# A change to a kernel

A Trainium2 kernel in raw Bass. Each change is traced through the code before it is run; then its result is given, and at the end why.

## The inputs

From the reference program:

~~~python
D_MODEL = 1024
BATCH = 1
SEQ = 256
DEPTH = 2
N_EVEN = (DEPTH + 1) // 2
N_ODD = DEPTH // 2
D_FF = 2816
NORM_EPS = 1e-6
ATTN_HEADS = 8
HEAD_DIM = 64
ATTN_WIDTH = ATTN_HEADS * HEAD_DIM
ROT_DIM = HEAD_DIM // 4
ROPE_THETA = 500000.0
MOBA_BLOCK = 256
MOBA_TOPK = 3
MOBA_Q_CHUNK = 32
LRU_WIDTH = 512
LRU_HEADS = 8
LRU_HEAD_DIM = LRU_WIDTH // LRU_HEADS
LRU_CONV = 4
LRU_C = 8.0
AB_IN = 3 * ATTN_WIDTH + 2 * LRU_WIDTH
AB_OUT = ATTN_WIDTH + LRU_WIDTH
SC_WIDTH = D_MODEL
SC_CONV = 3
D_MIX = D_MODEL
S5_WIDTH = D_MIX // 2
S5_GROUP_CH = 16
S5_GROUPS = S5_WIDTH // S5_GROUP_CH
S5_STATE = 64
S5_CHUNK = 128
GLA_WIDTH = D_MIX - S5_WIDTH
GLA_HEADS = 4
GLA_DK = GLA_WIDTH // 2
GLA_HEAD_K = GLA_DK // GLA_HEADS
GLA_HEAD_V = GLA_WIDTH // GLA_HEADS
GLA_GATE_RANK = 16
GLA_GATE_TAU = 16.0
GLA_CHUNK = 64
IN_SPLITS = (S5_WIDTH, S5_WIDTH + GLA_DK, S5_WIDTH + 2 * GLA_DK, S5_WIDTH + 2 * GLA_DK + GLA_WIDTH, S5_WIDTH + 2 * GLA_DK + 2 * GLA_WIDTH)
N_EXPERTS = 8
def setup_inputs(seed=0):
    out = dict(first_inputs(seed))
    for name, value in second_inputs(seed + 1).items():
        if name != "x":
            out[name + "_2"] = value
    return out
def setup_inputs(seed=0):
    import zlib
    import numpy as np
    out = dict(_drawn_inputs(seed))
    spreads = {}
    factors = {'lru_gate_a_b': 7.186,
     'lru_gate_x_b': 7.593,
     'mod_b_2': 3.749,
     's5_lam_re_2': 64.0,
     's5_lam_im_2': 29.344,
     's5_log_dt_2': 32.472,
     's5_b_re_2': 33.512,
     's5_b_im_2': 43.824,
     's5_c_re_2': 46.816,
     's5_c_im_2': 40.544,
     's5_b_glu_2': 51.32,
     'gla_b_alpha_2': 8.0,
     'gla_head_gain_2': 5.431,
     'moe_b_router_2': 4.804,
     'ln_ffn_b_2': 3.464}
    for name, (base, spread) in spreads.items():
        noise = np.random.default_rng([zlib.crc32(name.encode()), seed]).standard_normal(out[name].shape)
        drawn = base * np.exp(spread * noise) if base else spread * noise
        out[name] = jnp.asarray(drawn.astype(out[name].dtype))
    for name, factor in factors.items():
        out[name] = (out[name] * factor).astype(out[name].dtype)
    return out
~~~

## The kernel

This version passes the check below. Parts that the changes do not touch are left out, as marked.

~~~python
from contextlib import ExitStack
import numpy as np
import concourse.bass as bass
from concourse import mybir
F32 = mybir.dt.float32
F32R = mybir.dt.float32r
I32 = mybir.dt.int32
ALU = mybir.AluOpType
ACT = mybir.ActivationFunctionType
AX = mybir.AxisListType
P = 128
S = 256
NT = S // P
D = 1024
KD = D // P
FF1, FF2 = 2816, 3584
NF1, NF2 = FF1 // P, FF2 // P
HD = 64
NH = 8
NE = 8
BLK = 1024
EPS = 1e-6
LN_EPS = 1e-5
ALPHA = 4.0 ** 0.25
LRU_C = 8.0
TWO_PI = (6.28125, 0.0019350051879882812, 3.0199159819567e-07)
LEVELS = (64, 32, 16, 8, 4, 2, 1)
SUBS = [("ffn", NF1), ("ab", 10), ("ffn", NF1), ("ffn", NF1), ("c", 11), ("ffn", NF1),
        ("mix2", 10), ("ffn", NF2), ("mix2", 10), ("moe", NE * NF2)]
START = [0]
for _, n in SUBS:
    START.append(START[-1] + n)
NU = START[-1] + 1
FSTART = [0]
for kind, n in SUBS:
    FSTART.append(FSTART[-1] + (n if kind in ("ffn", "moe") else 0))
COLS = {}
_at = 0
for name, n in [("c", KD), ("norm_pre", 6 * KD), ("conv_w", 16), ("conv_b", 4), ("ga_b", 4),
                ("gx_b", 4), ("lam", 4), ("c_conv", 3 * KD), ("mod_b", 96), ("s5_d", 8),
                ("glu_b", 8), ("alpha_b", 4), ("re", 32), ("im", 32), ("ldt", 32)]:
    COLS[name] = (_at, n)
    _at += n
NCOL = _at
CONST = {}
# ... lines 46 to 50 left out
NCONST = _at
class Chain:
    def __init__(self, eng, sem):
        self.eng, self.sem, self.n, self.reg = eng, sem, 0, 0
    def link(self, ins):
        self.n += 1
        ins.then_inc(self.sem, 1)
        self.eng.wait_ge(self.sem, self.reg + self.n)
def ge(eng, sm, n, dyn=0):
    if not isinstance(dyn, int):
        eng.wait_ge(sm, dyn + n)
    elif n + dyn > 0:
        eng.wait_ge(sm, n + dyn)
def program(nc, A, out):
    with ExitStack() as ctx:
        def sb(name, shape, dt=F32):
            return ctx.enter_context(nc.sbuf_tensor(name, shape, dt))
        def sem(name):
            return ctx.enter_context(nc.semaphore(name))
# ... lines 70 to 75 left out
        X = sb("residual", [P, NT, D])
        XH, XL = sb("xT_hi", [P, KD, S], F32R), sb("xT_lo", [P, KD, S], F32R)
        MH, ML = sb("mixT_hi", [P, KD, S], F32R), sb("mixT_lo", [P, KD, S], F32R)
        ROW = sb("rows", [P, 3 * D])
        cst = sb("const", [P, NCONST])
        col = sb("cols", [P, NCOL])
        HH = [sb(f"h_hi{i}", [P, S], F32R) for i in range(2)]
        HL = [sb(f"h_lo{i}", [P, S], F32R) for i in range(2)]
        modT = sb("modT", [P, 96])
        small = sb("small", [P, 256])
        s5p = sb("s5p", [P, 27, 32])
        s5i = sb("s5i", [P, 32], I32)
        wau = sb("w_alpha", [16, S])
        RW = sb("router_w", [P, KD, NE])
        scr = sb("scratch", [P, 16384])
        PA = ctx.enter_context(nc.psum_tensor("acc", [P, 4, 512], F32))
        PB = ctx.enter_context(nc.psum_tensor("work", [P, 4, 512], F32))
        def C(name, i=0, n=1):
            return col[:, COLS[name][0] + i:COLS[name][0] + i + n]
        def K(name):
            return cst[:, CONST[name][0]:CONST[name][0] + CONST[name][1]]
        ident = K("ident")
        ones, eps_rms, eps_ln = (small[:, i:i + 1] for i in range(3))
        ss, rs, mu, nmu = (small[:, 8 + 2 * i:10 + 2 * i] for i in range(4))
        lru_k, lru_t = small[:, 16:20], [small[:, 20 + 4 * i:24 + 4 * i] for i in range(5)]
        c_act = small[:, 40:48]
        smax, nmax, ssum, srec = (small[:, 48 + 4 * i:52 + 4 * i] for i in range(4))
        gss, grs = small[:, 64:72], small[:, 72:80]
        rt = [small[:, 80 + 16 * i:96 + 16 * i].rearrange("p (t e) -> p t e", t=NT) for i in range(8)]
        rt1 = [small[:, 208 + 2 * i:210 + 2 * i] for i in range(6)]
        def view(at, n):
            return scr[:, at:at + n]
        XN = view(0, 2048).rearrange("p (t d) -> p t d", t=NT)
        XTF = view(2048, 2048).rearrange("p (k s) -> p k s", k=KD)
        TMP = view(2048, 2048).rearrange("p (t d) -> p t d", t=NT)
        SG = [view(4096 + 256 * i, 256) for i in range(2)]
        HF = [view(4608 + 256 * i, 256) for i in range(2)]
        ACC = view(5120, 2048).rearrange("p (t d) -> p t d", t=NT)
        JUNK = view(7168, 1024)
        E = view(8192, 8192).rearrange("p (c t s) -> p c t s", c=2, t=16)
        ET = view(5120, 2048)
        MACC = view(8192, 4096)
        MW = [view(12288 + 1024 * i, 1024) for i in range(3)]
        QK = view(0, 2048).rearrange("p (k s) -> p k s", k=8)
        LX = view(2048, 1040).rearrange("p (k s) -> p k s", k=4)
        LG, VA = view(3088, 1024), view(4112, 1024).rearrange("p (t d) -> p t d", t=NT)
        PR = [view(5136 + 384 * i, 384) for i in range(2)]
        PT = [view(5904 + 384 * i, 384) for i in range(2)]
        XC, RR, II, AA, TH, UU = (view(6672 + 1024 * i, 1024) for i in range(6))
        ROT = view(12816, 2048).rearrange("p (k s) -> p k s", k=8)
        LGW = ROW[:, 1024:2048].rearrange("p (g t m) -> p g t m", g=2, t=4)
        CXT = [view(256 * i, 256) for i in range(2)]
        CM = [view(512 + 258 * i, 258) for i in range(2)]
        CY = [view(1100 + 256 * i, 256) for i in range(2)]
        UT = view(0, 1024).rearrange("p (k s) -> p k s", k=4)
        QG, KG = view(1024, 512), view(1536, 512)
        AL = view(2048, 256)
        VG = view(2304, 1024).rearrange("p (t d) -> p t d", t=NT)
        GO = view(3328, 1024).rearrange("p (t d) -> p t d", t=NT)
        BT, DF, QS, KS = (view(4352 + 512 * i, 512) for i in range(4))
        MT = view(6400, 1024)
        LT = view(7424, 512)
        GJ = view(7936, 128)
        SC = ROW[:, 0:1536].rearrange("p (w h i) -> p w h i", w=3, h=4)
        OG = ROW[:, 1536:2560].rearrange("p (t d) -> p t d", t=NT)
        HG = ROW[:, 2560:3072]
        SBM = [view(1024 + 512 * i, 512).rearrange("p (c t m) -> p c t m", c=2, t=2) for i in range(2)]
        W = view(2048, 1024).rearrange("p (c t s) -> p c t s", c=2, t=2)
        PP = [view(3072 + 512 * i, 512) for i in range(4)]
        YT = view(5120, 1024).rearrange("p (k s) -> p k s", k=4)
        CRAW = view(6144, 1024).rearrange("p (c t h) -> p c t h", c=2, t=16)
        CS = ROW[:, 0:1536].rearrange("p (c t h) -> p c t h", c=3, t=16)
        GL = view(2048, 1024).rearrange("p (k s) -> p k s", k=4)
        cols_in, consts_in, x_in, router_in = (sem(n) for n in ("cols_in", "consts_in", "x_in", "router_in"))
        gain_in, lruw_in, ln_in, headgain_in, alphaw_in = (
            sem(n) for n in ("gain_in", "lruw_in", "ln_in", "headgain_in", "alphaw_in"))
        s5b_in, s5c_in = [sem(f"s5b_in{i}") for i in range(2)], sem("s5c_in")
        gu_landed = [sem(f"gu_landed{i}") for i in range(2)]
        d_landed = [sem(f"d_landed{i}") for i in range(2)]
        gu_hi, d_hi, gu_lo, d_lo = sem("gu_hi"), sem("d_hi"), sem("gu_lo"), sem("d_lo")
        gu_used, d_used = sem("gu_used"), sem("d_used")
        dve_step, pool_step = sem("dve_step"), sem("pool_step")
        small_ready, c_act_done = sem("small_ready"), sem("c_act_done")
        par_exp, par_angle, par_trig, par_ready = (sem("par_" + n) for n in ("exp", "angle", "trig", "ready"))
        mod_in = [sem(f"mod_in{i}") for i in range(3)]
        mod_term, mod_sums, mod_cols, mod_ready = (sem("mod_" + n) for n in ("term", "sums", "cols", "ready"))
        silu_done, h_ready = sem("silu_done"), sem("h_ready")
        sq_done, root_done, x_done, mean_done = (sem(n) for n in ("sq_done", "root_done", "x_done", "mean_done"))
        xn_done, xt_ps, xt_f, xt_h, xt_l = (sem(n) for n in ("xn_done", "xt_ps", "xt_f", "xt_h", "xt_l"))
        t_evac = sem("t_evac")
        mix_h, mix_l = sem("mix_h"), sem("mix_l")
        gt_ps = sem("gt_ps")
        a = {n: sem("ab_" + n) for n in (
            "v_sb", "rot", "roped", "scores", "masked", "nmax", "exp", "probs", "pT", "pT_sb", "av",
            "conv", "gates", "sig", "la", "ea", "neg", "root", "rec", "gelu")}
        c_x, c_y = sem("c_x_copied"), sem("c_y")
        g = {n: sem("gla_" + n) for n in (
            "vg_sb", "z", "zabs", "zexp", "diff", "exp", "qks", "scores", "masked", "o", "sq",
            "root", "gout", "og", "oT")}
        s = {n: sem("s5_" + n) for n in (
            "table", "c_ready", "bu", "bu_used", "prod", "y", "ysum", "gelu", "yh", "yl", "sig", "gated")}
        logits, route_d, route_e, moe_acc, out_done = (
            sem(n) for n in ("logits", "route_d", "route_e", "moe_acc", "out_done"))
        T_OF = {"ab": 16, "mix2": 9}
        TSTART = [0]
        for kind, _ in SUBS:
            TSTART.append(TSTART[-1] + T_OF.get(kind, 0))
        MIXES = {"ab": 5, "c": 8, "mix2": 3}
        MSTART = [0]
        for kind, _ in SUBS:
            MSTART.append(MSTART[-1] + MIXES.get(kind, 0))
        MOD_AT = [0, 2, 3]
        MOD_START = [START[b] for b in MOD_AT]
        SECOND = 6
        def tile2(x):
            return x.rearrange("p a b -> p (a b)")
        def c_bank(n, i):
            return (PA if n % 2 else PB)[:, i, 0:S]
        block = ctx.enter_context(nc.Block())
        @block.sync
        def _(sp):
            sp.dma_start(col[:, :], A["cols"]).then_inc(cols_in, 16)
            sp.dma_start(cst[:, :], A["consts"]).then_inc(consts_in, 16)
            def load(n, dyn=0):
                k = n % 2
                ge(sp, gu_lo, n - 1, dyn)
                sp.dma_start(raw_gu[k][:, :], A["w_gu"][dyn + n]).then_inc(gu_landed[k], 16)
                ge(sp, d_lo, n - 1, dyn)
                sp.dma_start(raw_d[k][:, :], A["w_d"][dyn + n]).then_inc(d_landed[k], 16)
            sp.dma_start(X[:, :, :], A["x"].rearrange("(t p) d -> p t d", p=P)).then_inc(x_in, 16)
# ... lines 206 to 216 left out
        def _(act):
            def hi_gu(n, dyn=0):
                k = n % 2
                act.wait_ge(gu_landed[k], dyn * 8 + 16 * (n // 2 + 1))
                ge(act, gu_used, n - 1, dyn)
                act.activation(wh_gu[k][:, :, :, :].rearrange("p a k n -> p (a k n)"), raw_gu[k][:, :],
                               ACT.Copy).then_inc(gu_hi, 1)
            def hi_d(n, dyn=0):
                k = n % 2
                act.wait_ge(d_landed[k], dyn * 8 + 16 * (n // 2 + 1))
                ge(act, d_used, n - 1, dyn)
                act.activation(wh_d[k][:, :], raw_d[k][:, :], ACT.Copy).then_inc(d_hi, 1)
            def hi(n, dyn=0):
                hi_gu(n, dyn)
                hi_d(n, dyn)
            sums = [0]
            def squares(t, src, bias=None):
                ge(act, sq_done, sums[0])
                act.activation(JUNK, src, ACT.Square, accum_out=ss[:, t:t + 1],
                               **({} if bias is None else {"bias": bias})).then_inc(sq_done, 1)
                sums[0] += 1
            def root(eps):
                act.wait_ge(sq_done, sums[0])
                act.activation(rs, ss, ACT.Sqrt, bias=eps, scale=1.0 / D).then_inc(root_done, 1)
            def pre(b):
# ... lines 242 to 253 left out
            def post(b):
                if b < SECOND:
                    act.wait_ge(d_used, START[b + 1])
                    for t in range(NT):
                        squares(t, tile2(PA[:, 2 * t:2 * t + 2, :]))
                    root(eps_rms)
                else:
                    act.wait_ge(mean_done, b - SECOND + 1)
                    for t in range(NT):
                        squares(t, TMP[:, t, :], nmu[:, t:t + 1])
                    root(eps_ln)
            def ffn(n0, dyn, nf):
                def steps(at):
                    for n in (n0, n0 + 1):
                        hi_gu(n + 1, at)
                        ge(act, gu_used, n + 1, at)
                        act.activation(SG[n % 2], PB[:, n % 2, 0:S], ACT.Silu).then_inc(silu_done, 1)
                        hi_d(n + 1, at)
                if n0 == 0:
                    steps(0)
                with act.Fori(1 if n0 == 0 else 0, nf // 2) as j:
                    steps(dyn + j * 2)
            def mix_hi(dst, src):
                act.activation(dst, src, ACT.Copy).then_inc(mix_h, 1)
            def ab(b):
                U = START[b]
                for u in range(7):
                    hi(U + u + 1)
                for h in range(NH):
                    act.wait_ge(a["nmax"], h + 1)
                    for q, (at, n) in enumerate(((0, P), (P, S))):
                        m = 2 * (h % 2) + q
                        act.activation(PR[h % 2][:, at:at + n], PR[h % 2][:, at:at + n], ACT.Exp,
                                       bias=nmax[:, m:m + 1], accum_out=ssum[:, m:m + 1]).then_inc(a["exp"], 1)
                    act.wait_ge(a["pT"], h + 1)
# ... lines 289 to 307 left out
            def cmix(b):
                U = START[b]
                for n in range(8):
                    hi(U + n + 1)
                    act.wait_ge(d_used, U + n + 1)
                    act.activation(CXT[n % 2], c_bank(n, 2), ACT.Copy).then_inc(c_x, 1)
                    act.wait_ge(c_y, n + 1)
                    mix_hi(MH[:, n, :], CY[n % 2])
                for u in range(8, 11):
                    hi(U + u + 1)
            def mix2(b):
# ... lines 319 to 329 left out
                for t in range(NT):
                    for h in range(4):
                        ge(act, g["sq"], 8 * n + 4 * t + h)
                        act.activation(GJ, PB[:, t, h * P:(h + 1) * P], ACT.Square,
                                       accum_out=gss[:, 4 * t + h:4 * t + h + 1]).then_inc(g["sq"], 1)
# ... lines 335 to 352 left out
            def moe(b):
                act.wait_ge(route_d, 1)
                act.activation(rt1[3], rt1[2], ACT.Exp).then_inc(route_e, 1)
                with act.Fori(0, NE) as e:
                    ffn(START[b], e * NF2, NF2)
# ... lines 358 to 383 left out
        def _(dve):
            chain = Chain(dve, dve_step)
            link = chain.link
            TT, TS, STT = dve.tensor_tensor, dve.tensor_scalar, dve.scalar_tensor_tensor
            def lo_gu(n, dyn=0):
                k = n % 2
                ge(dve, gu_hi, n + 1, dyn)
                wh, wl = (w[k][:, :, :, :].rearrange("p a k n -> p (a k n)") for w in (wh_gu, wl_gu))
                TT(wl, raw_gu[k][:, :], wh.bitcast(F32), ALU.subtract).then_inc(gu_lo, 1)
            def lo_d(n, dyn=0):
                k = n % 2
                ge(dve, d_hi, n + 1, dyn)
                TT(wl_d[k][:, :], raw_d[k][:, :], wh_d[k][:, :].bitcast(F32), ALU.subtract).then_inc(d_lo, 1)
            def lo(n, dyn=0):
                lo_gu(n, dyn)
                lo_d(n, dyn)
            def parameters():
# ... lines 401 to 404 left out
                def q(i):
                    return s5p[:, i, :]
# ... lines 407 to 409 left out
                link(TT(q(2), im, q(0), ALU.mult))
                link(TS(s5i[:, :], q(2), 1.0 / (2 * np.pi), None, ALU.mult))
                link(dve.tensor_copy(q(3), s5i[:, :]))
                link(STT(q(4), q(3), -TWO_PI[0], q(2), ALU.mult, ALU.add))
                link(STT(q(4), q(3), -TWO_PI[1], q(4), ALU.mult, ALU.add))
                link(STT(q(4), q(3), -TWO_PI[2], q(4), ALU.mult, ALU.add))
                link(TS(q(5), q(4), 3.1415925, -3.1415925, ALU.min, ALU.max))
                link(STT(q(7), q(5), -1.0, q(5), ALU.mult, ALU.max))
                link(TS(lru_t[1], lru_t[0], 1.0, None, ALU.add))
                TS(q(6), q(7), -1.0, float(np.pi / 2), ALU.mult, ALU.add).then_inc(par_angle, 1)
                dve.wait_ge(par_trig, 6)
                link(STT(q(13), q(8), 1.0, q(9), ALU.add, ALU.mult))
                link(TS(q(14), q(13), 1.0, None, ALU.add))
                TT(q(15), q(13), q(11), ALU.mult)
                link(TT(q(16), q(12), q(12), ALU.mult))
# ... lines 425 to 430 left out
                TT(q(21), q(17), re, ALU.mult)
                TT(q(22), q(18), im, ALU.mult)
                TT(q(23), q(18), re, ALU.mult)
                link(TT(q(24), q(17), im, ALU.mult))
                link(TT(q(21), q(21), q(22), ALU.add))
                link(TT(q(23), q(23), q(24), ALU.subtract))
                link(TT(q(25), q(21), q(20), ALU.mult))
                link(TT(q(26), q(23), q(20), ALU.mult))
                e_, w_, ln_, one_, d_ = lru_t
                link(TS(d_, w_, -1.0, None, ALU.add))
                link(TS(one_, d_, 0.0, None, ALU.is_equal))
                link(TT(d_, d_, one_, ALU.add))
                link(dve.reciprocal(d_, d_))
                link(TT(ln_, ln_, one_, ALU.add))
                link(TT(d_, d_, ln_, ALU.mult))
                link(TT(d_, d_, e_, ALU.mult))
                TS(lru_k, d_, -LRU_C, None, ALU.mult).then_inc(par_ready, 1)
            def modulation(i):
                v = slice(32 * i, 32 * i + 32)
                dve.wait_ge(mod_cols, i + 1)
                TT(modT[:, v], PB[:, 2, 0:32], C("mod_b", 32 * i, 32), ALU.add).then_inc(mod_ready, 1)
                if i == 2:
                    dve.wait_ge(mod_ready, 3)
                    for at in (8, 32, 56, 80):
                        last = TS(modT[:, at:at + 8], modT[:, at:at + 8], 1.0, None, ALU.add)
                    last.then_inc(mod_ready, 1)
                    dve.wait_ge(mod_ready, 4)
            roots = [0]
            def rstd():
                roots[0] += 1
                dve.wait_ge(root_done, roots[0])
                link(dve.reciprocal(rs, rs))
            def pre(b):
                if b < SECOND:
                    rstd()
                    for t in range(NT):
                        last = TS(XN[:, t, :], X[:, t, :], rs[:, t:t + 1], None, ALU.mult)
                    last.then_inc(xn_done, 1)
                m = 48 * ((b - SECOND) // 2) + 24 * (b % 2)
                for j in range(4):
                    dve.wait_ge(xt_ps, 4 * b + j + 1)
                    for k in (2 * j, 2 * j + 1):
                        src = PB[:, j, (k % 2) * S:(k % 2 + 1) * S]
                        if b < SECOND:
                            last = TS(XTF[:, k, :], src, C("norm_pre", 8 * b + k), None, ALU.mult)
                        else:
                            last = TS(XTF[:, k, :], src, modT[:, m + 8 + k:m + 9 + k], modT[:, m + k:m + k + 1],
                                      ALU.mult, ALU.add)
                    last.then_inc(xt_f, 1)
                for j in range(4):
                    dve.wait_ge(xt_h, 4 * b + j + 1)
                    TT(XL[:, 2 * j:2 * j + 2, :], XTF[:, 2 * j:2 * j + 2, :],
                       XH[:, 2 * j:2 * j + 2, :].bitcast(F32), ALU.subtract).then_inc(xt_l, 1)
                dve.wait_ge(xt_l, 4 * (b + 1))
            def post(b):
                if b < SECOND:
# ... lines 487 to 499 left out
                dve.wait_ge(gt_ps, n + 1)
                link(TS(ROW[:, 0:D], tile2(PB[:, 2:4, :]), 1.0, None, ALU.add))
                if moe_sum:
                    dve.wait_ge(moe_acc, NE + 1)
# ... lines 504 to 512 left out
                link(last)
                TS(nmu, mu, -1.0 / D, None, ALU.mult).then_inc(mean_done, 1)
                dve.wait_ge(mean_done, n + 1)
                rstd()
                for t in range(NT):
                    last = TS(X[:, t, :], TMP[:, t, :], nmu[:, t:t + 1], rs[:, t:t + 1], ALU.add, ALU.mult)
                link(last)
                dve.wait_ge(ln_in, 32 * (n + 1))
# ... lines 521 to 526 left out
            def ffn(n0, dyn, nf, f0, fdyn):
                steps, reg = chain.n, chain.reg
                with dve.Fori(0, nf // 2) as j:
                    at, chain.n, chain.reg = dyn + j * 2, steps, reg + j * 4
                    for r, n in enumerate((n0, n0 + 1)):
                        k = n % 2
                        lo_gu(n + 1, at)
                        dve.wait_ge(silu_done, fdyn + j * 2 + (f0 + r + 1))
                        link(TT(HF[k], SG[k], PB[:, k, S:2 * S], ALU.mult))
                        link(dve.tensor_copy(HH[k][:, :], HF[k]))
                        TT(HL[k][:, :], HF[k], HH[k][:, :].bitcast(F32), ALU.subtract).then_inc(h_ready, 1)
                        lo_d(n + 1, at)
                chain.n, chain.reg = steps + 2 * nf, reg
            mixed = [0]
            def mix_lo(dst, src, hi_part):
                mixed[0] += 1
                dve.wait_ge(mix_h, mixed[0])
                TT(dst, src, hi_part.bitcast(F32), ALU.subtract).then_inc(mix_l, 1)
            def product(n, part):
                dve.wait_ge(d_used if part == 2 else gu_used, n + 1)
            def evac(b, i, copy, n, part):
                product(n, part)
                copy(PB[:, (TSTART[b] + i) % 4, 0:S]).then_inc(t_evac, 1)
            def to(dst):
                return lambda ps: dve.tensor_copy(dst, ps)
            def ab(b):
                U = START[b]
# ... lines 554 to 571 left out
                for t in range(4):
                    xc = XC[:, t * S:(t + 1) * S]
                    link(TS(xc, LX[:, t, 1:257], C("conv_w", t), C("conv_b", t), ALU.mult, ALU.add))
                    link(STT(xc, LX[:, t, 2:258], C("conv_w", 4 + t), xc, ALU.mult, ALU.add))
                    link(STT(xc, LX[:, t, 3:259], C("conv_w", 8 + t), xc, ALU.mult, ALU.add))
                    STT(xc, LX[:, t, 4:260], C("conv_w", 12 + t), xc, ALU.mult, ALU.add).then_inc(a["conv"], 1)
                for h in range(NH):
# ... lines 579 to 585 left out
                    link(dve.reduce_max(smax[:, m + 1:m + 2], PR[k][:, P:3 * P], AX.X))
                    TS(nmax[:, m:m + 2], smax[:, m:m + 2], -1.0, None, ALU.mult).then_inc(a["nmax"], 1)
                    dve.wait_ge(a["exp"], 2 * h + 2)
                    link(dve.reciprocal(srec[:, m:m + 2], ssum[:, m:m + 2]))
                    TS(PR[k][:, 0:P], PR[k][:, 0:P], srec[:, m:m + 1], None, ALU.mult)
                    TS(PR[k][:, P:3 * P], PR[k][:, P:3 * P], srec[:, m + 1:m + 2], None, ALU.mult).then_inc(a["probs"], 1)
                    if k:
                        mix_lo(ML[:, h // 2, :], PB[:, 2 + (h // 2) % 2, 0:S], MH[:, h // 2, :])
                dve.wait_ge(a["sig"], 4)
                dve.wait_ge(a["conv"], 4)
                for t in range(4):
                    last = TS(RR[:, t * S:(t + 1) * S], RR[:, t * S:(t + 1) * S], lru_k[:, t:t + 1], None, ALU.mult)
                last.then_inc(a["la"], 1)
                dve.wait_ge(a["sig"], 8)
# ... lines 600 to 605 left out
                for t in range(4):
                    v = slice(t * S, (t + 1) * S)
                    last = dve.tensor_tensor_scan(TH[:, v], AA[:, v], II[:, v], 0.0, ALU.mult, ALU.add)
                link(last)
# ... lines 610 to 614 left out
            def cmix(b):
                U = START[b]
                dve.memset(CM[0][:, 0:2], 0.0)
                link(dve.memset(CM[1][:, 0:2], 0.0))
                for n in range(8):
# ... lines 620 to 623 left out
                    link(TT(CM[k][:, 2:258], gate_c, CXT[k], ALU.mult))
                    link(TS(CY[k], CM[k][:, 0:256], C("c_conv", n), None, ALU.mult))
                    link(STT(CY[k], CM[k][:, 1:257], C("c_conv", 8 + n), CY[k], ALU.mult, ALU.add))
                    link(STT(CY[k], CM[k][:, 2:258], C("c_conv", 16 + n), CY[k], ALU.mult, ALU.add))
# ... lines 628 to 631 left out
            def gla(b):
                U, n = START[b], (b - SECOND) // 2
                scaled = [lambda ps, k=k: TS(QG[:, k * S:(k + 1) * S], ps, HD ** -0.5, None, ALU.mult)
                          for k in range(2)]
                copies = scaled + [to(KG[:, 0:S]), to(KG[:, S:2 * S]), to(AL)] + [to(UT[:, t, :]) for t in range(4)]
# ... lines 637 to 660 left out
                def masked(level, item, pair):
                    m = ident.unsqueeze(1) if level is None else masks[:, level:level + 1, :]
                    m = m.broadcast_to([P, 4, P])
                    dst = SC[:, 0:2] if item == 0 else MT.rearrange("p (w h i) -> p w h i", w=2, h=4)
                    for t in range(2):
                        last = TT(dst[:, t], PB[:, 2 * pair + t, :].rearrange("p (h i) -> p h i", h=4), m, ALU.mult)
                    return last
# ... lines 668 to 688 left out
                for t in range(NT):
                    for h in range(4):
                        last = TS(OG[:, t, h * P:(h + 1) * P], PB[:, t, h * P:(h + 1) * P],
                                  grs[:, 4 * t + h:4 * t + h + 1], None, ALU.mult)
                link(last)
# ... lines 694 to 699 left out
                for t in range(NT):
                    tok = slice(t * P, (t + 1) * P)
                    mix_lo(ML[:, 4:8, tok], PB[:, 2 + t, :].rearrange("p (k s) -> p k s", k=4), MH[:, 4:8, tok])
            def s5(b):
# ... lines 704 to 713 left out
                link(TT(CS[:, 2], t3[2], t3[3], ALU.add))
                link(TS(CS[:, 2], CS[:, 2], -1.0, None, ALU.mult))
                def skip(t):
                    dve.wait_ge(s["y"], 8 * n + 2 * t + 2)
                    STT(YT[:, t, :], UT[:, t, :], C("s5_d", 4 * n + t), PB[:, t, 0:S],
                        ALU.mult, ALU.add).then_inc(s["ysum"], 1)
                PP3 = [x.rearrange("p (t s) -> p t s", t=2) for x in PP]
                for r in range(8):
                    R = 8 * n + r
# ... lines 723 to 734 left out
                    for c in range(2):
                        for t in range(2):
                            at = 16 * n + 2 * r + t
                            last = dve.tensor_tensor_scan(W[:, c, t, :], s5p[:, 14, at:at + 1].broadcast_to([P, S]),
                                                          W[:, c, t, :], 0.0, ALU.mult, ALU.add)
                    link(last)
# ... lines 741 to 755 left out
            def moe(b):
                L, key, oh1, oh2, comb, tmp, bias, w8 = rt
                m1, m2, d, ed, w1, w2 = rt1
                def over(x):
                    return x.unsqueeze(2).broadcast_to([P, NT, NE])
# ... lines 761 to 763 left out
                def largest(m, one_hot):
                    link(dve.reduce_max(m, L, AX.X))
                    link(TT(key, L, over(m), ALU.is_equal))
                    link(TT(key, key, w8, ALU.mult))
                    link(dve.reduce_max(w2, key, AX.X))
                    link(TT(one_hot, key, over(w2), ALU.is_equal))
                largest(m1, oh1)
                link(TS(tmp, oh1, -1.0, 1.0, ALU.mult, ALU.add))
                link(TT(L, L, tmp, ALU.mult))
                link(STT(L, oh1, -3.0e38, L, ALU.mult, ALU.add))
                largest(m2, oh2)
                TT(d, m2, m1, ALU.subtract).then_inc(route_d, 1)
                dve.wait_ge(route_e, 1)
                link(TS(w2, ed, 1.0, None, ALU.add))
                link(dve.reciprocal(w1, w2))
                link(TT(w2, ed, w1, ALU.mult))
# ... lines 780 to 797 left out
            for b, (kind, nf) in enumerate(SUBS):
                pre(b)
                if kind == "ffn":
                    ffn(START[b], 0, nf, FSTART[b], 0)
                    if b in MOD_AT:
                        modulation(MOD_AT.index(b))
                elif kind == "ab":
                    ab(b)
# ... lines 806 to 814 left out
        def _(pool):
            chain = Chain(pool, pool_step)
            link = chain.link
            TT = pool.tensor_tensor
            def table(n):
                pw = s5p[:, 2:4, 16 * n:16 * n + 16]
                t0, t1 = s5p[:, 4, 16 * n:16 * n + 16], s5p[:, 5, 16 * n:16 * n + 16]
                pool.memset(E[:, 0, :, 0:1], 1.0)
                pool.memset(E[:, 1, :, 0:1], 0.0)
                pool.tensor_copy(pw[:, 0], s5p[:, 11, 16 * n:16 * n + 16])
                link(pool.tensor_copy(pw[:, 1], s5p[:, 10, 16 * n:16 * n + 16]))
                w = 1
                while w < S:
                    pr, pi = (pw[:, c].unsqueeze(2).broadcast_to([P, 16, w]) for c in range(2))
                    et = ET[:, 0:16 * w].rearrange("p (t s) -> p t s", t=16)
                    re0, im0 = E[:, 0, :, 0:w], E[:, 1, :, 0:w]
                    re1, im1 = E[:, 0, :, w:2 * w], E[:, 1, :, w:2 * w]
                    TT(re1, re0, pr, ALU.mult)
                    link(TT(et, im0, pi, ALU.mult))
                    link(TT(re1, re1, et, ALU.subtract))
                    TT(im1, re0, pi, ALU.mult)
                    link(TT(et, im0, pr, ALU.mult))
                    link(TT(im1, im1, et, ALU.add))
                    w *= 2
                    if w < S:
                        TT(t0, pw[:, 0], pw[:, 0], ALU.mult)
                        link(TT(t1, pw[:, 1], pw[:, 1], ALU.mult))
                        link(TT(pw[:, 1], pw[:, 0], pw[:, 1], ALU.mult))
                        TT(pw[:, 0], t0, t1, ALU.subtract)
                        link(TT(pw[:, 1], pw[:, 1], pw[:, 1], ALU.add))
                pool.memset(small[:, 6:7], 0.0).then_inc(s["table"], 1)
            def modulation(i):
                if i == 0:
                    pool.wait_ge(c_act_done, 1)
                def load(n, dyn=0):
                    if i or n >= 3:
                        ge(pool, mod_term, 32 * i + n - 2, dyn)
                    pool.dma_start(MW[n % 3], A["w_mod"][dyn + (32 * i + n)]).then_inc(mod_in[n % 3], 16)
                loads = [11, 11, 10]
                for n in range(3):
                    load(n)
                for n in range(32):
                    acc, c = MACC[:, (n // 8) * BLK:(n // 8 + 1) * BLK], c_act[:, n % 8:n % 8 + 1]
                    pool.wait_ge(mod_in[n % 3], 16 * (loads[n % 3] * i + n // 3 + 1))
                    if n % 8 == 0:
                        pool.tensor_scalar(acc, MW[n % 3], c, None, ALU.mult).then_inc(mod_term, 1)
                    else:
                        link(pool.tensor_scalar(MW[n % 3], MW[n % 3], c, None, ALU.mult))
                        TT(acc, acc, MW[n % 3], ALU.add).then_inc(mod_term, 1)
                    pool.wait_ge(mod_term, 32 * i + n + 1)
                    if n + 3 < 32:
                        load(n + 3)
                pool.memset(small[:, 7:8], 0.0).then_inc(mod_sums, 1)
            pool.dma_start(rt[6], A["router_b"]).then_inc(router_in, 16)
            pool.dma_start(rt[7], A["first"]).then_inc(router_in, 16)
            pool.dma_start(RW[:, :, :], A["router_w"]).then_inc(router_in, 16)
            for b, (kind, _) in enumerate(SUBS):
                if b < SECOND:
                    if b:
                        pool.wait_ge(x_done, b)
                    pool.dma_start(ROW[:, 0:D], A["norm_post"][b:b + 1, :].broadcast_to([P, D])).then_inc(gain_in, 16)
                    if b == 0:
                        pool.dma_start(LGW, A["lru_gates"]).then_inc(lruw_in, 16)
                    if b in MOD_AT:
                        modulation(MOD_AT.index(b))
                    if b == 5:
                        pool.wait_ge(par_ready, 1)
                        table(0)
                    continue
                n = (b - SECOND) // 2
                pool.wait_ge(x_done, b)
                if kind == "mix2":
                    pool.dma_start(HG, A["head_gain"][n:n + 1, :].broadcast_to([P, 512])).then_inc(headgain_in, 16)
                    pool.dma_start(wau[:, :], A["w_alpha"][n]).then_inc(alphaw_in, 16)
                    for j in range(8):
                        pool.wait_ge(g["exp"], 8 * n + j + 1)
                        if j:
                            pool.wait_ge(g["scores"], 9 * n + j + 1)
                        TT(QS, DF, QG, ALU.mult).then_inc(g["qks"], 1)
                        TT(KS, DF, KG, ALU.mult).then_inc(g["qks"], 1)
                    pool.wait_ge(g["og"], n + 1)
                    pool.dma_start(CRAW, A["s5_c"][n]).then_inc(s5c_in, 16)
                    for r in range(8):
                        if r >= 2:
                            pool.wait_ge(s["bu"], 8 * n + r - 1)
                        pool.dma_start(SBM[r % 2], A["s5_b"][n, r]).then_inc(s5b_in[r % 2], 16)
                    pool.wait_ge(s["y"], 8 * (n + 1))
                pool.dma_start(ROW[:, D:2 * D], A["ln_g"][b - SECOND:b - SECOND + 1, :].broadcast_to([P, D])).then_inc(ln_in, 16)
                pool.dma_start(ROW[:, 2 * D:3 * D], A["ln_b"][b - SECOND:b - SECOND + 1, :].broadcast_to([P, D])).then_inc(ln_in, 16)
                if b == SECOND + 1:
                    table(1)
        @block.tensor
        def _(pe):
            def mm3(out_, w, m, start, stop):
                pe.matmul(out_, w[0], m[0], start=start, stop=False)
                pe.matmul(out_, w[0], m[1], start=False, stop=False)
                return pe.matmul(out_, w[1], m[0], start=False, stop=stop)
            def gu_block(n, half, out_, mh, ml, ks=KD):
                k_ = n % 2
                for k in range(ks):
                    last = mm3(out_, (wh_gu[k_][:, half, k, :], wl_gu[k_][:, half, k, :]),
                               (mh[:, k, :], ml[:, k, :]), k == 0, k == ks - 1)
                return last
            def d_block(n, out_, mh, ml):
                k_ = n % 2
                wh, wl = (w[k_][:, :].rearrange("p (k n) -> p k n", k=KD) for w in (wh_d, wl_d))
                for k in range(KD):
                    last = mm3(out_, (wh[:, k, :], wl[:, k, :]), (mh[:, k, :], ml[:, k, :]), k == 0, k == KD - 1)
                return last
            def flat(n, part):
                k = n % 2
                if part == 2:
                    return wh_d[k][:, :], wl_d[k][:, :]
                return tuple(w[k][:, part].rearrange("p k n -> p (k n)") for w in (wh_gu, wl_gu))
            def row_block(n, part, lhs, start, stop):
                wh, wl = flat(n, part)
                for t in range(NT):
                    for h in range(2):
                        last = mm3(PA[:, 2 * t + h, :], tuple(x[:, t * P:(t + 1) * P] for x in lhs),
                                   (wh[:, h * 512:(h + 1) * 512], wl[:, h * 512:(h + 1) * 512]), start, stop)
                return last
            def pre(b):
                if b < SECOND:
                    pe.wait_ge(xn_done, b + 1)
                else:
                    pe.wait_ge(x_done, b)
                if b == 0:
                    pe.wait_ge(consts_in, 16)
                src = XN if b < SECOND else X
                for j in range(4):
                    for k in (2 * j, 2 * j + 1):
                        for t in range(NT):
                            at = (k % 2) * S + t * P
                            last = pe.transpose(PB[:, j, at:at + P], src[:, t, k * P:(k + 1) * P], ident)
                    last.then_inc(xt_ps, 1)
                pe.wait_ge(xt_l, 4 * (b + 1))
            def gate_rows(b):
                m = 48 * ((b - SECOND) // 2) + 24 * (b % 2) + 16
                for k in range(KD):
                    last = pe.matmul(PB[:, 2 + k // 4, (k % 4) * P:(k % 4 + 1) * P],
                                     modT[:, m + k:m + k + 1].broadcast_to([P, P]), ident, start=True, stop=True)
                last.then_inc(gt_ps, 1)
            def gate_up(n, dyn=0):
                ge(pe, gu_lo, n + 1, dyn)
                gu_block(n, 0, PB[:, n % 2, 0:S], XH, XL)
                gu_block(n, 1, PB[:, n % 2, S:2 * S], XH, XL).then_inc(gu_used, 1)
            def down(n, dyn, f, fdyn, start, stop):
                ge(pe, d_lo, n + 1, dyn)
                ge(pe, h_ready, f + 1, fdyn)
                row_block(n, 2, (HH[n % 2], HL[n % 2]), start, stop).then_inc(d_used, 1)
            def mod_columns(i):
                pe.wait_ge(mod_sums, i + 1)
                for k in range(32):
                    last = pe.matmul(PB[:, 2, k:k + 1], MACC[:, k * P:(k + 1) * P], ones, start=True, stop=True)
                last.then_inc(mod_cols, 1)
            def ffn(n0, dyn, nf, f0, fdyn):
                gate_up(n0, dyn)
                gate_up(n0 + 1, dyn)
                down(n0, dyn, f0, fdyn, True, False)
                with pe.Fori(0, nf // 2 - 1) as j:
                    for r in (2, 3):
                        gate_up(n0 + r, dyn + j * 2)
                        down(n0 + r - 1, dyn + j * 2, f0 + r - 1, fdyn + j * 2, False, False)
                if n0 in MOD_START:
                    mod_columns(MOD_START.index(n0))
                down(n0 + nf - 1, dyn, f0 + nf - 1, fdyn, False, True)
            def unit(n, parts):
                pe.wait_ge(gu_lo, n + 1)
                last = parts[0](n, 0)
                if parts[1]:
                    last = parts[1](n, 1)
                last.then_inc(gu_used, 1)
                pe.wait_ge(d_lo, n + 1)
                parts[2](n, 2).then_inc(d_used, 1)
            count = [0]
            def T(n, part):
                i = count[0]
                count[0] += 1
                if i >= 4:
                    pe.wait_ge(t_evac, i - 3)
                ps = PB[:, i % 4, 0:S]
                return gu_block(n, part, ps, XH, XL) if part < 2 else d_block(n, ps, XH, XL)
            def wide(bank, kk):
                def block_(n, part):
                    wh, wl = (w.rearrange("p (k n) -> p k n", k=2) for w in flat(n, part))
                    for k in range(2):
                        for t in range(NT):
                            m = slice(t * P, (t + 1) * P)
                            last = mm3(PA[:, bank + t, :], (XH[:, 2 * kk + k, m], XL[:, 2 * kk + k, m]),
                                       (wh[:, k, :], wl[:, k, :]), kk == 0 and k == 0, kk == 3 and k == 1)
                    return last
                return block_
            def rows(k, lhs):
                return lambda n, part: row_block(n, part, lhs(k), k == 0, k == KD - 1)
            def mix(k):
                return MH[:, k, :], ML[:, k, :]
            def project(b, first):
                pe.wait_ge(mix_l, MSTART[b + 1])
                r = [rows(k, mix) for k in range(KD)]
                unit(first, r[0:3])
                unit(first + 1, r[3:6])
                unit(first + 2, [r[6], None, r[7]])
            def ab(b):
                U = START[b]
# ... lines 1019 to 1033 left out
                def scores(h):
                    if h >= 2:
                        pe.wait_ge(a["masked"], h - 1)
                    q, t = slice(64 * (h % 2), 64 * (h % 2) + 64), h // 2
                    pe.matmul(PB[:, h % 2, 0:P], QK[q, t, 0:P], QK[q, 4 + t, 0:P], start=True, stop=True)
                    pe.matmul(PB[:, h % 2, P:3 * P], QK[q, t, P:S], QK[q, 4 + t, :], start=True,
                              stop=True).then_inc(a["scores"], 1)
# ... lines 1041 to 1067 left out
            def cmix(b):
                U = START[b]
                for n in range(8):
                    if n >= 2:
                        pe.wait_ge(c_y, n - 1)
                    def tile(i, n=n):
                        return lambda u, part: (gu_block(u, part, c_bank(n, i), XH, XL) if part < 2
                                                else d_block(u, c_bank(n, i), XH, XL))
                    unit(U + n, [tile(0), tile(1), tile(2)])
                project(b, U + 8)
            def mix2(b):
# ... lines 1079 to 1091 left out
                def pair_scores(q, k, pair):
                    for t in range(2):
                        for h in range(4):
                            hp, tok = slice(64 * (h % 2), 64 * (h % 2) + 64), (h // 2) * S + t * P
                            at = (2 * t + h // 2) * P
                            last = pe.matmul(PB[:, 2 * pair + h % 2, at:at + P], k[hp, tok:tok + P],
                                             q[hp, tok:tok + P], start=True, stop=True)
                    return last
                pe.wait_ge(g["zabs"], n + 1)
                pair_scores(QG, KG, 0).then_inc(g["scores"], 1)
                for j in range(8):
# ... lines 1103 to 1107 left out
                    for h in range(4):
                        hp, tok = slice(64 * (h % 2), 64 * (h % 2) + 64), (h // 2) * S
                        at = (h // 2) * P
                        last = pe.matmul(PB[:, 2 + h % 2, at:at + P], KS[hp, tok:tok + P], QS[hp, tok + P:tok + S],
                                         start=True, stop=True)
                    last.then_inc(g["scores"], 1)
                pe.wait_ge(g["masked"], 9 * (n + 1))
                pe.wait_ge(g["vg_sb"], 2 * (n + 1))
                for h in range(4):
                    v0, v1 = (VG[:, t, h * P:(h + 1) * P] for t in range(2))
                    o = slice(h * P, (h + 1) * P)
                    odd, r = h % 2, h // 2
                    pe.matmul(PB[:, 0, o], SC[:, odd, r, :], v0, start=True, stop=True)
# ... lines 1121 to 1128 left out
                def bu(r):
                    R = 8 * n + r
                    pe.wait_ge(s5b_in[r % 2], 16 * (4 * n + r // 2 + 1))
                    if r >= 2:
                        pe.wait_ge(s["bu_used"], R - 1)
                    for c in range(2):
                        for t in range(2):
                            last = pe.matmul(PA[:, 2 * (r % 2) + c, t * S:(t + 1) * S], SBM[r % 2][:, c, t, :],
                                             UT[:, r // 2, :], start=True, stop=True)
                    last.then_inc(s["bu"], 1)
# ... lines 1139 to 1152 left out
                def glu(j):
                    def block_(n_, part):
                        wh, wl = (w.rearrange("p (k n) -> p k n", k=4) for w in flat(n_, part))
                        for c in range(2):
                            m = slice(c * P, (c + 1) * P)
                            for k in range(4):
                                last = mm3(PB[:, 2 * j + c, 0:S], (wh[:, k, m], wl[:, k, m]),
                                           (XH[:, k, :], XL[:, k, :]), k == 0, k == 3)
                        return last
                    return block_
                unit(U + 6, [glu(0), None, glu(1)])
                project(b, U + 7)
            def moe(b):
                for t in range(NT):
                    for k in range(KD):
                        last = pe.matmul(PB[:, 2, 8 * t:8 * t + 8], XTF[:, k, t * P:(t + 1) * P], RW[:, k, :],
                                         start=k == 0, stop=k == KD - 1)
                last.then_inc(logits, 1)
                with pe.Fori(0, NE) as e:
                    pe.wait_ge(moe_acc, e + 1)
                    ffn(START[b], e * NF2, NF2, FSTART[b], e * NF2)
# ... lines 1174 to 1189 left out
def kernel(**inputs):
    import concourse.bacc as bacc
    from concourse.bass_utils import run_bass_kernel_spmd
    I = {k: np.asarray(v) for k, v in inputs.items()}
    w_gu = np.zeros((NU, P, 2, BLK), np.float32)
    w_d = np.zeros((NU, P, BLK), np.float32)
    def put(n, part, block):
        if part == 2:
            w_d[n] = block
        else:
            w_gu[n, :, part] = block
    def tcol(w, j):
        c = w[:, j * P:(j + 1) * P]
        if c.shape[1] < P:
            c = np.pad(c, ((0, 0), (0, P - c.shape[1])))
        return c.reshape(KD, P, P).transpose(1, 0, 2).reshape(P, BLK)
    def wide(w, i):
        return w[2 * i * P:(2 * i + 2) * P].reshape(2, P, 512).transpose(1, 0, 2).reshape(P, BLK)
    def rows(w, k):
        return w[k * P:(k + 1) * P]
    def put_ffn(n, wg, wu, wd):
        for f in range(wg.shape[1] // P):
            put(n + f, 0, tcol(wg, f))
            put(n + f, 1, tcol(wu, f))
            put(n + f, 2, rows(wd, f))
    def put_list(n, blocks):
        for i, blk in enumerate(blocks):
            if blk is not None:
                put(n + i // 3, i % 3, blk)
    w_mod = I["mod_w_2"].reshape(2, KD, P, 6, BLK).transpose(0, 3, 1, 2, 4).reshape(96, P, BLK)
# ... lines 1220 to 1236 left out
    for e in range(NE):
        put_ffn(START[9] + e * NF2, I["moe_w_gate_2"][0, e], I["moe_w_up_2"][0, e], I["moe_w_down_2"][0, e])
    def cols(x):
        return np.asarray(x, np.float32).reshape(-1, P).T
    parts = {
# ... lines 1242 to 1295 left out
    aps = {n: nc.dram_tensor("in_" + n, x.shape, mybir.dt.from_np(x.dtype), kind="ExternalInput").ap()
           for n, x in arrays.items()}
    out = nc.dram_tensor("out", (S, D), F32, kind="ExternalOutput").ap()
# ... lines 1299 to 1302 left out
~~~

## The check

Each version is built for the chip and then run in the instruction-level simulator with its race detector on. The run must end, and the outputs must be finite and agree with the reference within bounds. A version can fail by a data race, a semaphore race, a deadlock, NaN or inf, wrong values, a read of memory that it has not written, or a refusal by the build. The simulator fills memory that was never written with NaN and refuses most reads of bytes that still belong to an earlier tile. The race detector takes semaphore waits and drains, with what follows from them, as order. Queue order serves between TensorE's matmuls and transposes, except in the row-tile case below; on another engine it does not order a compute instruction's write after an earlier compute instruction's read, whatever the distance. It also counts as data races, when nothing orders them, two engines on one PSUM bank and 32-partition quadrant, reads included; two matmuls from different row tiles of one tiling mode into one bank and quadrant; and two Pool instructions in which different Q7 cores both read or both write the same 16 partitions, the cores being counted from each operand's start partition. A wait on an engine's compute instruction covers its earlier compute instructions. Most reads of SBUF or PSUM bytes last written under another tensor's name are refused, padding included.

## Change 1, to the kernel above

~~~diff
--- before.py
+++ after.py
@@ -114,7 +114,7 @@
         JUNK = view(7168, 1024)
         E = view(8192, 8192).rearrange("p (c t s) -> p c t s", c=2, t=16)
         ET = view(5120, 2048)
-        MACC = view(8192, 4096)
+        MACC = view(0, 3072)
         MW = [view(12288 + 1024 * i, 1024) for i in range(3)]
         QK = view(0, 2048).rearrange("p (k s) -> p k s", k=8)
         LX = view(2048, 1040).rearrange("p (k s) -> p k s", k=4)
@@ -158,7 +158,7 @@
         small_ready, c_act_done = sem("small_ready"), sem("c_act_done")
         par_exp, par_angle, par_trig, par_ready = (sem("par_" + n) for n in ("exp", "angle", "trig", "ready"))
         mod_in = [sem(f"mod_in{i}") for i in range(3)]
-        mod_term, mod_sums, mod_cols, mod_ready = (sem("mod_" + n) for n in ("term", "sums", "cols", "ready"))
+        mod_term, mod_sums, mod_cols = (sem("mod_" + n) for n in ("term", "sums", "cols"))
         silu_done, h_ready = sem("silu_done"), sem("h_ready")
         sq_done, root_done, x_done, mean_done = (sem(n) for n in ("sq_done", "root_done", "x_done", "mean_done"))
         xn_done, xt_ps, xt_f, xt_h, xt_l = (sem(n) for n in ("xn_done", "xt_ps", "xt_f", "xt_h", "xt_l"))
@@ -184,7 +184,7 @@
         MSTART = [0]
         for kind, _ in SUBS:
             MSTART.append(MSTART[-1] + MIXES.get(kind, 0))
-        MOD_AT = [0, 2, 3]
+        MOD_AT = [0, 2, 3, 7]
         MOD_START = [START[b] for b in MOD_AT]
         SECOND = 6
         def tile2(x):
@@ -446,15 +446,11 @@
                 link(TT(d_, d_, e_, ALU.mult))
                 TS(lru_k, d_, -LRU_C, None, ALU.mult).then_inc(par_ready, 1)
             def modulation(i):
-                v = slice(32 * i, 32 * i + 32)
+                v = slice(24 * i, 24 * i + 24)
                 dve.wait_ge(mod_cols, i + 1)
-                TT(modT[:, v], PB[:, 2, 0:32], C("mod_b", 32 * i, 32), ALU.add).then_inc(mod_ready, 1)
-                if i == 2:
-                    dve.wait_ge(mod_ready, 3)
-                    for at in (8, 32, 56, 80):
-                        last = TS(modT[:, at:at + 8], modT[:, at:at + 8], 1.0, None, ALU.add)
-                    last.then_inc(mod_ready, 1)
-                    dve.wait_ge(mod_ready, 4)
+                link(TT(modT[:, v], PB[:, 2, 0:24], C("mod_b", 24 * i, 24), ALU.add))
+                v = slice(24 * i + 8, 24 * i + 16)
+                link(TS(modT[:, v], modT[:, v], 1.0, None, ALU.add))
             roots = [0]
             def rstd():
                 roots[0] += 1
@@ -846,23 +842,23 @@
             def modulation(i):
                 if i == 0:
                     pool.wait_ge(c_act_done, 1)
+                pool.wait_ge(xt_l, 4 * (MOD_AT[i] + 1))
                 def load(n, dyn=0):
                     if i or n >= 3:
-                        ge(pool, mod_term, 32 * i + n - 2, dyn)
-                    pool.dma_start(MW[n % 3], A["w_mod"][dyn + (32 * i + n)]).then_inc(mod_in[n % 3], 16)
-                loads = [11, 11, 10]
+                        ge(pool, mod_term, 24 * i + n - 2, dyn)
+                    pool.dma_start(MW[n % 3], A["w_mod"][dyn + (24 * i + n)]).then_inc(mod_in[n % 3], 16)
                 for n in range(3):
                     load(n)
-                for n in range(32):
+                for n in range(24):
                     acc, c = MACC[:, (n // 8) * BLK:(n // 8 + 1) * BLK], c_act[:, n % 8:n % 8 + 1]
-                    pool.wait_ge(mod_in[n % 3], 16 * (loads[n % 3] * i + n // 3 + 1))
+                    pool.wait_ge(mod_in[n % 3], 16 * (8 * i + n // 3 + 1))
                     if n % 8 == 0:
                         pool.tensor_scalar(acc, MW[n % 3], c, None, ALU.mult).then_inc(mod_term, 1)
                     else:
                         link(pool.tensor_scalar(MW[n % 3], MW[n % 3], c, None, ALU.mult))
                         TT(acc, acc, MW[n % 3], ALU.add).then_inc(mod_term, 1)
-                    pool.wait_ge(mod_term, 32 * i + n + 1)
-                    if n + 3 < 32:
+                    pool.wait_ge(mod_term, 24 * i + n + 1)
+                    if n + 3 < 24:
                         load(n + 3)
                 pool.memset(small[:, 7:8], 0.0).then_inc(mod_sums, 1)
             pool.dma_start(rt[6], A["router_b"]).then_inc(router_in, 16)
@@ -901,6 +897,8 @@
                     pool.wait_ge(s["y"], 8 * (n + 1))
                 pool.dma_start(ROW[:, D:2 * D], A["ln_g"][b - SECOND:b - SECOND + 1, :].broadcast_to([P, D])).then_inc(ln_in, 16)
                 pool.dma_start(ROW[:, 2 * D:3 * D], A["ln_b"][b - SECOND:b - SECOND + 1, :].broadcast_to([P, D])).then_inc(ln_in, 16)
+                if b in MOD_AT:
+                    modulation(MOD_AT.index(b))
                 if b == SECOND + 1:
                     table(1)
         @block.tensor
@@ -964,7 +962,7 @@
                 row_block(n, 2, (HH[n % 2], HL[n % 2]), start, stop).then_inc(d_used, 1)
             def mod_columns(i):
                 pe.wait_ge(mod_sums, i + 1)
-                for k in range(32):
+                for k in range(24):
                     last = pe.matmul(PB[:, 2, k:k + 1], MACC[:, k * P:(k + 1) * P], ones, start=True, stop=True)
                 last.then_inc(mod_cols, 1)
             def ffn(n0, dyn, nf, f0, fdyn):
~~~

### Trace

**1. The diff, hunk by hunk.**
- `MACC`: scratch floats 8192..12287 become 0..3071, with three 1024-blocks in place of four.
- `mod_ready`: the semaphore is removed.
- `MOD_AT`: `[0, 2, 3]` becomes `[0, 2, 3, 7]`, so `MOD_START` gains START[7].
- DVE `modulation`: 24 columns of `modT` per call, read from `PB[:, 2, 0:24]`. The +1 on the scale columns moves into each call, through `link`.
- Pool `modulation`: gains a wait on `xt_l`, and runs 24 units with 8 loads per `MW` slot.
- Pool main loop: `modulation` is called for b = 7, before `table(1)`.
- PE `mod_columns`: 24 matmuls into `PB[:, 2, k:k+1]`.

**2. Does the new split compute the same table?** Four calls of 24 units give 96, the first dimension of `w_mod`, indexed by `24 * i + n`. The columns covered are 0..23, 24..47, 48..71 and 72..95. The +1 falls on 8..15, 32..39, 56..63 and 80..87, the same starts as the old `(8, 32, 56, 80)`. Use is at `m = 48 * ((b - SECOND) // 2) + 24 * (b % 2)`: b = 6, 7, 8, 9 read from 0, 24, 48 and 72. Call 3 runs at b = 7 and is first needed at b = 9. The values and the timing of their first use agree.

**3. Semaphore counts on Pool.** The slots n % 3 get 8 loads each per call. For i = 1, n = 0 the wait is 16 * 9 on `mod_in[0]`; for i = 3, n = 23 it is 16 * (24 + 7 + 1) = 512 = 16 * 32 on `mod_in[2]`. Both are exact totals. `load(n)` for i > 0 waits `mod_term` ≥ 24i + n - 2: at i = 1, n = 0 that is 22, already passed, because the previous call ended on 24. The reload at n + 3 waits 24i + n + 1, the term just consumed. These counts close.

**4. Can `MACC` at 0..3071 meet `XN` (0..2047) or `XTF` (2048..4095)?** Pool waits `xt_l` ≥ 4 * (b + 1): 4, 12, 16, 32. The `xt_l` increment is on the DVE subtraction that reads `XTF`, after `xt_h`, which follows the ACT reads. The transposes that read `XN` come before `xt_ps`, which DVE waits for first. So all those uses are finished. At the other end, `mod_columns` reads `MACC` before the last `down`, whose `d_used` increment follows on PE in program order; for b < `SECOND` the ACT `post` waits for `d_used`. Part of the DVE `post` is left out. For b ≥ 6 its printed `gt_ps` wait comes from a PE instruction whose call site is left out.

**5. `MW` and `E` at b = 7.** `MW` is 12288..15359, inside `E` (8192..16383). The table for n = 0 serves sub-layer 6, and Pool has passed `x_done` ≥ 7 and `xt_l` ≥ 32 before loading. Afterwards `table(1)` writes `E`; Pool's last wait, `mod_term` ≥ 24 * 3 + 24, covers the last read of `MW`. `ET` (5120..7167) does not touch `MACC`. No conflict appears here.

**6. Could b = 7 deadlock?** Pool needs `x_done` 7 and `xt_l` 32, both from work before the FFN of sub-layer 7. PE then needs `mod_sums` 4 before its last `down`. DVE finishes its FFN loop without needing that `down`, then waits `mod_cols` 4. No cycle shows. START[9] is not in `MOD_START`, so the MoE loop does not repeat `mod_columns`.

**7. DVE neighbours in `modulation`.** The old `mod_ready` waits ordered the +1 after the adds. Now `link(TT(...))` waits on `dve_step` before the `TS` in place, and a second `link` follows. After `ffn`, `chain.n = steps + 2 * nf` and `reg` is restored. The removal of `mod_ready` loses no printed order.

**8. Who next writes PSUM bank 2 after the DVE read?** For i = 0, 1, 2 the sub-layers are below SECOND. The next PE user of that bank is a later `pre`, which waits `xn_done`; DVE raises it after `modulation`. For i = 3 the sub-layer is 7, where a gate row is also needed. DVE `post` reads `tile2(PB[:, 2:4, :])` after `gt_ps`, and PE writes it in `gate_rows`: `pe.matmul(PB[:, 2 + k // 4, ...], ..., start=True, stop=True)`. For k = 0 this covers columns 0..127 of bank 2, the very columns 0..23 that call 3 reads.

**9. Is that write held behind the DVE read?** The PE order at the end of the FFN is `mod_columns(3)`, then `down`, which waits `d_lo` and `h_ready`. DVE raises both inside its FFN loop, before `modulation(3)`. `gate_rows` itself has no wait. So if it follows the FFN, it may run while DVE is still at `TT(modT[:, v], PB[:, 2, 0:24], ...)`, or before it. The Trainium skill's PSUM page states that TensorE and VectorE on one bank and quadrant at once raise a collision, with no arbitration by the hardware.

**10. Could the omitted PE loop close it?** The call site of `gate_rows` is left out. After `modulation(3)` the DVE's next printed exchange with PE is `dve.wait_ge(gt_ps, n + 1)`, which needs `gate_rows` already done. A PE wait on a DVE increment between those two would have to sit in unseen lines, and the diff adds none. If the call stood before the FFN, `mod_columns` would overwrite columns 0..23 of the gate row before `post` reads it, giving wrong values. Since mix2 uses all of PB through its body, the call after the body is the likelier place.

**11. Other places.** The operands are legal: GpSimd touches only SBUF, and the matmul shapes are unchanged apart from the count. The router load and the logits in bank 2 belong to b = 9, behind later `xt_l` waits.

**12. Weighing.** The arithmetic, the counts and the scratch aliasing hold. The fault is the reuse of PSUM bank 2 in sub-layer 7, where the modulation columns and the gate row now share a bank with no printed order between the DVE read and the PE write. The race detector should report it as a data race; wrong values are the less likely alternative, if the gate row comes earlier.

Verdict before the run: it fails with a data race (chance of passing: 7 in 100).

### Result

The version failed with a data race.

~~~text
PsumBankConflict: PSUM bank conflict (core 0): DVE READ(work) and the earlier PE WRITE(work) both use PSUM bank 6, partitions 0-31, and nothing orders them: the earlier instruction is PE instruction #9117 and engine DVE is only synchronized with PE instructions through #9102.
Prior Instruction I-7716 :  PE Matmult out=[dt.float32@work_set+1280:[[2048, 128], [1, 128]]] in=[dt.float32@const_set:[[2048, 128], [1, 128]], dt.float32@modT_set+42:[[96, 128], [0, 128]]] start_tensor_calc=True stop_tensor_calc=True tile_size=(128, 128) tile_position=(0, 0) 
Current Instruction I-2351 : DVE TensorTensor wait:S[mod_cols]>=4 out=[dt.float32@modT_set+72:[[96, 128], [1, 24]]] in=[dt.float32@work_set+1024:[[2048, 128], [1, 24]], dt.float32@cols_set+184:[[324, 128], [1, 24]]] op=AluOpType.add  update:S[dve_step]++1
~~~

## Trying a fix

Steps 8 and 9 found it. The DVE add at `mod_cols` 4 reads `work` bank 6 (`PB[:, 2, 0:24]`). PE #9117, reading `modT` column 42, is k = 2 of `gate_rows(7)`, fifteen instructions past the synchronised #9102. A PE wait on that add must precede `gate_rows`.

~~~diff
--- before.py
+++ after.py
@@ -159,5 +159,5 @@
         par_exp, par_angle, par_trig, par_ready = (sem("par_" + n) for n in ("exp", "angle", "trig", "ready"))
         mod_in = [sem(f"mod_in{i}") for i in range(3)]
-        mod_term, mod_sums, mod_cols = (sem("mod_" + n) for n in ("term", "sums", "cols"))
+        mod_term, mod_sums, mod_cols, mod_ready = (sem("mod_" + n) for n in ("term", "sums", "cols", "ready"))
         silu_done, h_ready = sem("silu_done"), sem("h_ready")
         sq_done, root_done, x_done, mean_done = (sem(n) for n in ("sq_done", "root_done", "x_done", "mean_done"))
@@ -449,5 +449,6 @@
                 v = slice(24 * i, 24 * i + 24)
                 dve.wait_ge(mod_cols, i + 1)
-                link(TT(modT[:, v], PB[:, 2, 0:24], C("mod_b", 24 * i, 24), ALU.add))
+                TT(modT[:, v], PB[:, 2, 0:24], C("mod_b", 24 * i, 24), ALU.add).then_inc(mod_ready, 1)
+                dve.wait_ge(mod_ready, i + 1)
                 v = slice(24 * i + 8, 24 * i + 16)
                 link(TS(modT[:, v], modT[:, v], 1.0, None, ALU.add))
@@ -948,4 +949,6 @@
                 pe.wait_ge(xt_l, 4 * (b + 1))
             def gate_rows(b):
+                if b in MOD_AT:
+                    pe.wait_ge(mod_ready, MOD_AT.index(b) + 1)
                 m = 48 * ((b - SECOND) // 2) + 24 * (b % 2) + 16
                 for k in range(KD):
~~~

`gate_rows(7)` now waits for the fourth `mod_ready`, raised by the very add that reads bank 2. That add waits only for `mod_cols`, which PE raises earlier, so no cycle appears. The DVE's own wait keeps the in-place +1 ordered and the increments in sequence. The remaining risk is a second fault in the moved `MACC` or in left-out lines; the printed waits cover its known neighbours, so a pass is likely. Chance of passing: 89 in 100.

The patched version passed the check.

The pass confirms the added order in the check; the patched version was not run on a chip. The patch cures the fault. It gives up the overlap of all eight `gate_rows(7)` matmuls with the DVE add, though four write bank 3. "must precede `gate_rows`" is too strong: call 3 alone could instead put its columns in `PB[:, 1]`, which is idle at that point of sub-layer 7 (untried). At b = 0, 2 and 3 the last FFN unit may still be using that bank, so calls 0 to 2 could not do the same without a further wait. That the call follows `down` rests on left-out lines. Other `MOD_AT` sub-layers wait for `xn_done`.

## Why change 1 failed

The deciding rule, from the check and the Trainium skill's PSUM page, goes by bank and quadrant: two engines on one pair need an order between them, even where their columns are disjoint.

Before the change, `modulation` ran only at b = 0, 2, 3. No gate row exists there, and the next PE use of the bank waits for `xn_done`.

A chip risks a collision error and wrong reads; moreover the k = 0 matmul overwrites columns 0..23.

The trace in hindsight. The trace reached the real cause. Steps 8 and 9 decided it, and both hold.

Step 11 is false in "The router load and the logits in bank 2 belong to b = 9, behind later `xt_l` waits": Pool issues the router DMAs before its sub-layer loop, into `rt[6]`, `rt[7]` and `RW`. Only the logits are b = 9.

Step 10 guessed the call site, which is left out. Between #9102 and #9117 lie the 12 matmuls of `row_block` and the first gate matmuls, which supports a call after the last `down`. The alternative of wrong values from an earlier gate row did not arise.

Step 4 left the DVE `post` partly open; the patched version keeps `MACC` at 0..3071 and passed.

To carry over. When a step that hands PSUM columns from TensorE to VectorE is moved into a new phase, find the next TensorE write to that bank and quadrant and the order that holds it behind the VectorE read, even where the columns are disjoint.
